# A change to a kernel

A Trainium2 kernel in raw Bass. Each change is traced through the code before it is run; then its result is given, and at the end why.

## The reference

~~~python
import jax, jax.numpy as jnp
from jax import lax
import numpy as np
D_MODEL = 1024
BATCH = 1
SEQ = 512
DEPTH = 1
GLA_HEADS = 4
GLA_QK = D_MODEL // 2
GLA_V = D_MODEL
GLA_DK = GLA_QK // GLA_HEADS
GLA_DV = GLA_V // GLA_HEADS
GLA_LOWRANK = 16
GLA_LOGIT_NORM = 16.0
HGRN_EXPAND = 128
HGRN_HEADS = D_MODEL // HGRN_EXPAND
HGRN_K = D_MODEL
HGRN_V = D_MODEL
HGRN_DV = HGRN_V // HGRN_HEADS
D_FF = ((8 * D_MODEL // 3 + 255) // 256) * 256
CONV_W = 3
CHUNK = 64
EPS = 1e-6
IN_SIZES = (GLA_QK, GLA_QK, GLA_V, GLA_V, GLA_LOWRANK,
            HGRN_K, HGRN_K, HGRN_V, HGRN_V, D_MODEL, D_MODEL)
D_IN = sum(IN_SIZES)
kernel_name = "hybrid_gla_hgrn2_convffn_adaln"
def rmsnorm(x, w):
    x32 = x.astype(jnp.float32)
    return x32 * lax.rsqrt(jnp.mean(x32 * x32, axis=-1, keepdims=True) + EPS) * w.astype(jnp.float32)
def chunk_gated_linear_attn(q, k, v, log_g, scale):
    B, T, H, dk = q.shape
    dv = v.shape[-1]
    N = T // CHUNK
    def blk(t):
        return t.astype(jnp.float32).reshape(B, N, CHUNK, H, t.shape[-1]).transpose(0, 3, 1, 2, 4)
    q, k, v, log_g = blk(q) * scale, blk(k), blk(v), blk(log_g)
    b = jnp.cumsum(log_g, axis=3)
    b_ref = b[..., CHUNK // 2 - 1:CHUNK // 2, :]
    b_last = b[..., -1:, :]
    causal = jnp.tril(jnp.ones((CHUNK, CHUNK), dtype=bool))
    scores = jnp.einsum('bhnik,bhnjk->bhnij', q * jnp.exp(b - b_ref), k * jnp.exp(b_ref - b))
    scores = jnp.where(causal, scores, 0.0)
    o_intra = jnp.einsum('bhnij,bhnjv->bhniv', scores, v)
    chunk_state = jnp.einsum('bhnjk,bhnjv->bhnkv', k * jnp.exp(b_last - b), v)
    chunk_decay = jnp.exp(b_last[..., 0, :])
    def step(S, inp):
        d, u = inp
        return d[..., None] * S + u, S
    _, S_prev = lax.scan(step, jnp.zeros((B, H, dk, dv), jnp.float32),
                         (jnp.moveaxis(chunk_decay, 2, 0), jnp.moveaxis(chunk_state, 2, 0)))
    S_prev = jnp.moveaxis(S_prev, 0, 2)
    o_inter = jnp.einsum('bhnik,bhnkv->bhniv', q * jnp.exp(b), S_prev)
    return (o_intra + o_inter).transpose(0, 2, 3, 1, 4).reshape(B, T, H, dv)
def token_mixer(h, w_in, w_gk2, b_gk2, gla_norm_w, lb, hgrn_norm_w, w_out):
    B, T, _ = h.shape
    proj = h @ w_in
    idx = np.cumsum(np.array(IN_SIZES))[:-1].tolist()
    gq, gk, gv, gg, glr, hq, hf, hi, hg, ma, mb = jnp.split(proj, idx, axis=-1)
    def heads(t, n):
        return t.reshape(B, T, n, t.shape[-1] // n)
    log_alpha = jax.nn.log_sigmoid((glr @ w_gk2 + b_gk2).astype(jnp.float32)) / GLA_LOGIT_NORM
    o_a = chunk_gated_linear_attn(heads(gq, GLA_HEADS), heads(gk, GLA_HEADS), heads(gv, GLA_HEADS),
                                  heads(log_alpha, GLA_HEADS), GLA_DK ** -0.5)
    y_a = (rmsnorm(o_a, gla_norm_w) * jax.nn.silu(heads(gg, GLA_HEADS))).reshape(B, T, GLA_V)
    sf = jax.nn.sigmoid(hf.astype(jnp.float32))
    f = lb + (1.0 - lb) * sf
    key = (1.0 - lb) * jax.nn.sigmoid(-hf.astype(jnp.float32))
    o_b = chunk_gated_linear_attn(heads(jax.nn.silu(hq), HGRN_HEADS), heads(key, HGRN_HEADS),
                                  heads(hi, HGRN_HEADS), heads(jnp.log(f), HGRN_HEADS), HGRN_EXPAND ** -0.5)
    y_b = (rmsnorm(o_b, hgrn_norm_w) * jax.nn.silu(heads(hg, HGRN_HEADS))).reshape(B, T, HGRN_V)
    merged = jax.nn.sigmoid(ma) * y_a + jax.nn.sigmoid(mb) * y_b
    return merged @ w_out
def conv_ffn(h, w_up, conv_w, conv_b, w_down):
    u = h @ w_up
    u = lax.conv_general_dilated(u, conv_w[:, None, :].astype(u.dtype), window_strides=(1,),
                                 padding=[(CONV_W - 1, 0)],
                                 dimension_numbers=('NWC', 'WIO', 'NWC'),
                                 feature_group_count=2 * D_FF) + conv_b
    gate, up = jnp.split(u, 2, axis=-1)
    return (jax.nn.silu(gate) * up) @ w_down
def setup_inputs(seed: int = 0) -> dict:
    key = jax.random.key(seed)
    ks = jax.random.split(key, 20)
    def nrm(k, shape, scale):
        return jax.random.normal(k, shape, jnp.float32) * scale
    return {
        "x": nrm(ks[0], (BATCH, SEQ, D_MODEL), 1.0),
        "c": nrm(ks[1], (BATCH, D_MODEL), 1.0),
        "w_ada": nrm(ks[2], (DEPTH, D_MODEL, 6 * D_MODEL), 0.5 * D_MODEL ** -0.5),
        "b_ada": nrm(ks[3], (DEPTH, 6 * D_MODEL), 0.02),
        "norm_mix_w": 1.0 + nrm(ks[4], (DEPTH, D_MODEL), 0.02),
        "w_in": nrm(ks[5], (DEPTH, D_MODEL, D_IN), D_MODEL ** -0.5),
        "w_gk2": nrm(ks[6], (DEPTH, GLA_LOWRANK, GLA_QK), GLA_LOWRANK ** -0.5),
        "b_gk2": nrm(ks[7], (DEPTH, GLA_QK), 0.1),
        "gla_norm_w": 1.0 + nrm(ks[8], (DEPTH, GLA_DV), 0.02),
        "hgrn_lb": nrm(ks[9], (DEPTH + 1, HGRN_K), 0.1),
        "hgrn_norm_w": 1.0 + nrm(ks[10], (DEPTH, HGRN_DV), 0.02),
        "w_out": nrm(ks[11], (DEPTH, D_MODEL, D_MODEL), D_MODEL ** -0.5),
        "norm_ffn_w": 1.0 + nrm(ks[12], (DEPTH, D_MODEL), 0.02),
        "w_up": nrm(ks[13], (DEPTH, D_MODEL, 2 * D_FF), D_MODEL ** -0.5),
        "conv_w": nrm(ks[14], (DEPTH, CONV_W, 2 * D_FF), CONV_W ** -0.5),
        "conv_b": nrm(ks[15], (DEPTH, 2 * D_FF), 0.02),
        "w_down": nrm(ks[16], (DEPTH, D_FF, D_MODEL), D_FF ** -0.5),
        "final_norm_w": 1.0 + nrm(ks[17], (D_MODEL,), 0.02),
    }
def reference(x, c, w_ada, b_ada, norm_mix_w, w_in, w_gk2, b_gk2, gla_norm_w, hgrn_lb,
              hgrn_norm_w, w_out, norm_ffn_w, w_up, conv_w, conv_b, w_down, final_norm_w):
    out_dtype = x.dtype
    lb_all = jnp.cumsum(jax.nn.softmax(hgrn_lb.astype(jnp.float32), axis=0), axis=0)
    c_act = jax.nn.silu(c.astype(jnp.float32))
    h_res = x
    for l in range(DEPTH):
        ada = c_act @ w_ada[l] + b_ada[l]
        sh_a, sc_a, g_a, sh_f, sc_f, g_f = [t[:, None, :] for t in jnp.split(ada, 6, axis=-1)]
        h = rmsnorm(h_res, norm_mix_w[l]) * (1.0 + sc_a) + sh_a
        h_res = h_res + g_a * token_mixer(h, w_in[l], w_gk2[l], b_gk2[l], gla_norm_w[l],
                                          lb_all[l], hgrn_norm_w[l], w_out[l])
        h = rmsnorm(h_res, norm_ffn_w[l]) * (1.0 + sc_f) + sh_f
        h_res = h_res + g_f * conv_ffn(h, w_up[l], conv_w[l], conv_b[l], w_down[l])
    return rmsnorm(h_res, final_norm_w).astype(out_dtype)
_drawn_inputs = setup_inputs
def setup_inputs(seed=0):
    import zlib
    import numpy as np
    out = dict(_drawn_inputs(seed))
    spreads = {}
    factors = {'b_ada': 2.736,
     'norm_mix_w': 8.0,
     'w_gk2': 2.728,
     'b_gk2': 8.0,
     'gla_norm_w': 27.145,
     'hgrn_lb': 8.0,
     'hgrn_norm_w': 22.985,
     'norm_ffn_w': 22.748,
     'conv_b': 21.99,
     'final_norm_w': 8.503}
    for name, (base, spread) in spreads.items():
        noise = np.random.default_rng([zlib.crc32(name.encode()), seed]).standard_normal(out[name].shape)
        drawn = base * np.exp(spread * noise) if base else spread * noise
        out[name] = __import__('jax').numpy.asarray(drawn.astype(out[name].dtype))
    for name, factor in factors.items():
        out[name] = (out[name] * factor).astype(out[name].dtype)
    return out
~~~

## The kernel

This version passes the check below. Parts that the changes do not touch are left out, as marked.

~~~python
from contextlib import ExitStack
import concourse.bass as bass
from concourse import mybir
F32 = mybir.dt.float32
F32R = mybir.dt.float32r
BF16 = mybir.dt.bfloat16
U32 = mybir.dt.uint32
ALU = mybir.AluOpType
ACT = mybir.ActivationFunctionType
P = 128
D = 1024
T = 512
KT = D // P
TT = T // P
# ... lines 15 to 24 left out
EPS = 1e-6
# ... lines 26 to 28 left out
HF, HI, HG, MA, MB = (HQ + i * D for i in range(1, 6))
# ... lines 30 to 36 left out
U_OUT = U_MIX + GROUPS * NU
U_UP = U_OUT + KT
U_DOWN = U_UP + 2 * FT
# ... lines 40 to 45 left out
B_PROJ, B_MISC, B_STATE, B_O = 0, 2, 4, 6
V_BANKS = (0, 1, 4, 5)
OUT_BANKS = (0, 1, 4, 5)
TAKE_AFTER = (0, 1, 3, 5)
# ... lines 50 to 89 left out
def build(nc, x, c, w_ada, b_ada, norm_mix_w, w_in, w_gk2, b_gk2, gla_norm_w, hgrn_lb, hgrn_norm_w,
          w_out, norm_ffn_w, w_up, conv_w, conv_b, w_down, final_norm_w, out):
    ctx = ExitStack()
    with ctx:
# ... lines 94 to 109 left out
        cols = sb("cols", [P, 64])
        eps_c, one_c = cols[:, 0:1], cols[:, 1:2]
        c_act = cols[:, 2:10]
        a_mix = cols[:, 10:18]
        lb, omlb = cols[:, 18:26], cols[:, 26:34]
        a_ffn = cols[:, 34:42]
        ssq, rst = cols[:, 45:49], cols[:, 49:53]
        qscale = cols[:, 53:54]
        frs = cols[:, 54:58]
# ... lines 119 to 132 left out
        x_tok = si("x_tok", [P, TT, D])
# ... lines 134 to 143 left out
        ada_w = sm("ada_w", [P, 2, D])
        ada_acc = sm("ada_acc", [P, D])
# ... lines 146 to 171 left out
        hres_tok = sf("hres_tok", [P, TT, D])
        conv = sf("conv", [P, 6, T])
        n_tmp = sf("n_tmp", [P, 2, T])
        rn2 = sf("rn2", [P, T])
        fw_b = sf("fw_b", [P, D])
        p0_hi = sf("p0_hi", [P, T], F32R)
        p0_lo = sf("p0_lo", [P, T], F32R)
        gf_b = sf("gf_b", [P, D])
        gf_dram = nc.dram_tensor("gf_dram", [D], F32, kind="Internal").ap()
        xT_dram = nc.dram_tensor("xT_saved_dram", [P, KT, T], F32, kind="Internal").ap()
        ps = ctx.enter_context(nc.psum_tensor("ps", [P, 8, T], F32))
# ... lines 183 to 266 left out
        ss2_done = sem("ss2_done")
        ha_made = sem("ha_made")
        rn2_step = sem("rn2_step")
        a_ffn_made = sem("a_ffn_made")
        n_made = sem("n_made")
        n_hi_made = sem("n_hi_made")
        n_lo_made = sem("n_lo_made")
# ... lines 274 to 307 left out
        def _(sp):
# ... lines 309 to 311 left out
            for i in range(PIECES):
                if i >= 2:
                    sp.wait_ge(ada0_summed, i - 1)
                for a in range(2):
                    c0 = a * D + 2 * i * P
# ... lines 317 to 326 left out
            def ada_loads(g, ms):
                for m in ms:
# ... lines 329 to 332 left out
                    sp.dma_start(ada_w[:, m % 2], wada_v[:, m, bass.ds(g * D + 2 * D, D)]
# ... lines 334 to 354 left out
            for j in range(KT):
                load(U_OUT + j, wout_v[:, :, j * P:(j + 1) * P], U_OUT + j - RAW + 1)
                if j == 5:
# ... lines 358 to 362 left out
                    sp.dma_start(fw_b[:], final_norm_w.rearrange("(a d) -> a d", a=1).to_broadcast([P, D])
                                 ).then_inc(fw_in, 16)
                if j == 7:
                    sp.wait_ge(gf_saved, 16)
                    sp.dma_start(gf_b[:], gf_dram.rearrange("(a d) -> a d", a=1).to_broadcast([P, D])
                                 ).then_inc(gf_in, 16)
            with sp.Fori(0, 7) as r:
                for m in range(6):
                    u = U_UP + m
                    load(u, wup_v[:, :, bass.ds(r * 3 * P + (m // 2) * P + (m % 2) * D_FF, P)],
                         r * 6 + u - RAW + 1)
            for m in range(2):
                u = U_UP + 42 + m
# ... lines 376 to 392 left out
        def _(pool):
# ... lines 394 to 415 left out
            def times_q(g, h, q):
                s = h % 2
                pool.wait_ge(exp_made, g * 15 + 5 * h + 4)
                pool.tensor_tensor(qs[:, s], qs[:, s], q, ALU.mult).then_inc(qq_made, 1)
                pool.wait_ge(exp_made, g * 15 + 5 * h + 5)
                pool.tensor_tensor(qe[:, s], qe[:, s], q, ALU.mult).then_inc(qq_made, 1)
            def gate_mul(g, j):
                n = S_A + j if j < TT else S_B + j - TT
                pool.wait_ge(taken_act, g * N_ACT + act_count(n))
                pool.tensor_tensor(sg[:, j % 2, 0:2 * P], sg[:, j % 2, 0:2 * P], sg[:, j % 2, 2 * P:T], ALU.mult
# ... lines 426 to 428 left out
                pool.tensor_tensor(gate[:, j], gate[:, j], sg[:, j % 2, 0:2 * P], ALU.mult).then_inc(gated, 1)
            def both(g, t):
                pool.wait_ge(y_made, g * 3 * TT + TT + 2 * t + 2)
                pool.tensor_tensor(gate[:, t], gate[:, t], gate[:, TT + t], ALU.add).then_inc(summed, 1)
# ... lines 433 to 450 left out
            with pool.Fori(0, 7) as r:
                for q in range(3):
                    pool.wait_ge(gate_made, r * 3 + q + 1)
                    pool.wait_ge(conv_made, r * 6 + 2 * q + 2)
                    pool.tensor_tensor(prod[:, bass.ds(r * 3 + q, 1), :].rearrange("p a t -> p (a t)"),
                                       conv[:, 2 * q], conv[:, 2 * q + 1], ALU.mult).then_inc(prod_made, 1)
            pool.wait_ge(gate_made, 22)
            pool.wait_ge(conv_made, 44)
            pool.tensor_tensor(prod[:, 21], conv[:, 0], conv[:, 1], ALU.mult).then_inc(prod_made, 1)
        @block.scalar
        def _(act):
# ... lines 462 to 484 left out
            act.activation(cols[:, 62:63], one_c, ACT.Sigmoid).then_inc(start_act, 1)
            act.wait_ge(c_turned, 1)
            act.activation(c_act, ps[:, 1, 0:KT], ACT.Sigmoid).then_inc(start_act, 1)
            act.activation(cols[:, 61:62], one_c, ACT.Sqrt).then_inc(start_act, 1)
# ... lines 489 to 499 left out
            act.activation(rst[:, :], rst[:, :], ACT.Sqrt).then_inc(start_act, 1)
# ... lines 501 to 515 left out
            for k in range(KT):
                act.wait_ge(xs_made, k + 1)
                act.activation(h_hi[:, k], xs[:, k % 2], ACT.Identity, bias=ada[:, k:k + 1]).then_inc(h_hi_made, 1)
                act.activation(h_full[:, k], xs[:, k % 2], ACT.Identity, bias=ada[:, k:k + 1]
# ... lines 520 to 525 left out
            act.activation(lbt[:, 1:3].rearrange("p a k -> p (a k)"), lbt[:, 1:3].rearrange("p a k -> p (a k)"),
                           ACT.Exp).then_inc(start_act, 1)
            act.wait_ge(lr_done, 1)
            act.activation(lrT[:, :], ps[:, B_MISC], ACT.Copy).then_inc(lr_taken, 1)
            def exps(g, h, inv):
# ... lines 531 to 536 left out
                act.activation(kp[:, s], d_last[:, s], ACT.Exp, scale=-inv).then_inc(exp_made, 1)
                act.activation(decay[:, h], bcum[:, s, CHUNK - 1::CHUNK], ACT.Exp, scale=inv).then_inc(exp_made, 1)
                act.activation(ks[:, s], d_ref[:, s], ACT.Exp, scale=-inv).then_inc(exp_made, 1)
                act.activation(qs[:, s], d_ref[:, s], ACT.Exp, scale=inv).then_inc(exp_made, 1)
                act.activation(qe[:, s], bcum[:, s], ACT.Exp, scale=inv).then_inc(exp_made, 1)
            def softplus(g):
# ... lines 543 to 545 left out
                act.activation(lg[:, 1], lg[:, 1], ACT.Exp, scale=-1.0).then_inc(soft_step, 1)
                act.wait_ge(soft_step, g * 3 + 2)
                act.activation(lg[:, 1], lg[:, 1], ACT.Ln, bias=one_c).then_inc(soft_step, 1)
# ... lines 549 to 561 left out
            def hgrn_rms(g):
# ... lines 563 to 570 left out
                act.activation(cols[:, 62:63], one_c, ACT.Sigmoid)
            def root(g, i, a, b, dv):
                act.wait_ge(sq_made, g * 12 + b)
                act.wait_ge(y_made, g * 12)
                act.activation(rn[:, a:b], rms[:, a:b], ACT.Ln, bias=eps_c, scale=SCALE2 / dv).then_inc(rms_made, 1)
                act.wait_ge(rms_made, g * 2 + i + 1)
                act.activation(rn[:, a:b], rn[:, a:b], ACT.Exp, scale=-0.5).then_inc(rn_made, 1)
# ... lines 578 to 591 left out
            def group(g, first, last):
                v0 = 0 if first else 2
                q0 = 4 if first else 0
                for n in range(NU):
# ... lines 596 to 599 left out
                    if n == 8:
                        for i in range(2):
                            act.wait_ge(sig_made, g * 4 + i + 1)
                            act.activation(lg[:, i], lg[:, i], ACT.Ln, bias=lb[:, bass.ds(g * 2 + i, 1)],
                                           scale=omlb[:, bass.ds(g * 2 + i, 1)]).then_inc(ln_made, 1)
# ... lines 605 to 607 left out
                    if n == 11:
                        exps(g, 2, 1.0)
                    for m in (HI_AT_FIRST if first else HI_AT).get(n, ()):
                        split_hi_g(g, m)
                    if n == 3 and not first:
                        take_merged(g - 1)
                    if n == 12:
                        take_kT(g, 1)
                        take_kT(g, 2)
                    if n == 13:
                        gla_rms(g)
                    if n == 16:
                        hgrn_rms(g)
                    if last and n == 17:
                        merged_hi_early()
                    act.wait_ge(proj_done, g * NU + U_MIX + n + 1)
                    bank = ps[:, V_BANKS[n] if first and n < 4 else B_PROJ + (U_MIX + n) % 2]
                    if v0 <= n < v0 + 4:
                        act.activation(v[:, n - v0], bank, ACT.Copy).then_inc(taken_act, 1)
                    elif n == q0:
                        act.wait_ge(qq_made, g * 6)
                        act.activation(qry[:, 1], bank, ACT.Copy).then_inc(taken_act, 1)
                    elif n == q0 + 1:
                        act.wait_ge(kk_made, g * 6)
                        act.activation(key[:, 1], bank, ACT.Copy).then_inc(taken_act, 1)
                    elif n in (6, 7):
                        i = n - 6
                        if i == 0:
                            act.wait_ge(la_made, g + 1)
                            act.wait_ge(scan_made, g * 3 + 1)
                        else:
                            act.wait_ge(kk_made, g * 6 + 2)
                        act.activation(lg[:, i], bank, ACT.Sigmoid).then_inc(sig_made, 1)
                        act.activation(key[:, i], bank, ACT.Sigmoid, scale=-1.0).then_inc(taken_act, 1)
                    elif S_HQ <= n < S_B:
                        act.wait_ge(qq_made, g * 6 + 2)
                        act.activation(qry[:, n - S_HQ], bank, ACT.Sigmoid).then_inc(sig_made, 1)
                    else:
                        j = n - S_A if n < S_HQ else n - S_B + TT
                        if last and n == NU - 1:
                            merged_hi_late(0, 2)
                        if not first or j >= 2:
                            act.wait_ge(gated, g * 2 * TT + j - 1)
                        act.activation(sg[:, j % 2], bank, ACT.Sigmoid).then_inc(taken_act, 1)
            group(0, True, False)
            with act.Fori(1, GROUPS - 1) as g:
                group(g, False, False)
            group(GROUPS - 1, False, True)
            merged_hi_late(2, 6)
            def split_u(u):
                split_hi(u, 16 * raw_count(u), u - 5)
            split_hi(U_OUT + 2, 16 * raw_count(U_OUT + 2), U_OUT)
            split_hi(U_OUT + 3, 16 * raw_count(U_OUT + 3), U_OUT)
            act.wait_ge(mt_done, GROUPS * TT)
            for k in (6, 7):
# ... lines 663 to 669 stand in the diff
                    act.wait_ge(sq2_summed, j - 2)
                act.activation(n_tmp[:, j % 2] if j else rn2[:], hres[:, j], ACT.Square).then_inc(sq2_made, 1)
                act.wait_ge(a_ffn_made, 1)
                act.activation(prod[:, KT + j], hres[:, j], ACT.Copy, scale=a_ffn[:, j:j + 1]).then_inc(ha_made, 1)
# ... lines 674 to 682 stand in the diff
                               ).then_inc(n_hi_made, 1)
            split_u(U_UP + 4)
            split_u(U_UP + 5)
            def conv_unit(r, m):
                u = U_UP + m
                if not (isinstance(r, int) and m < 2):
                    split_hi(u + AHEAD, (r * 2 + raw_count(u + AHEAD)) * 16, r * 6 + u + AHEAD - 5)
                ch = r * 3 + (m // 2) + (m % 2) * FT
                act.wait_ge(proj_done, r * 6 + u + 1)
                act.activation(conv[:, m], ps[:, m], ACT.Identity, bias=vecs[:, bass.ds(ch + V_CONVB, 1)],
                               scale=vecs[:, bass.ds(ch + V_TAP2, 1)]).then_inc(conv_a, 1)
            def silu_unit(r, m):
                act.wait_ge(conv_made, r * 6 + m + 1)
                act.activation(conv[:, m], conv[:, m], ACT.Silu).then_inc(gate_made, 1)
            for m in range(6):
                conv_unit(0, m)
                if m % 2:
                    silu_unit(0, m - 1)
            with act.Fori(1, 7) as r:
                for m in range(6):
                    act.wait_ge(prod_made, r * 3 + m // 2 - 2)
                    conv_unit(r, m)
                    if m % 2:
                        silu_unit(r, m - 1)
            def prod_hi(r, f, free, dst=None):
                act.wait_ge(prod_made, r * 6 + f + 1)
                act.wait_ge(proj_done, free)
                act.activation(dst if dst is not None else h_hi[:, f % 6], prod[:, bass.ds(r * 6 + f, 1), :].rearrange("p a t -> p (a t)"),
                               ACT.Copy).then_inc(p_hi_made, 1)
            act.wait_ge(prod_made, 19)
            for m in range(2):
                u = U_UP + 42 + m
                split_hi(u + AHEAD, 16 * raw_count(u + AHEAD), u + AHEAD - 5)
                if m == 1:
                    prod_hi(0, 0, 0, p0_hi[:])
                act.wait_ge(proj_done, u + 1)
                ch = 21 + m * FT
                act.activation(conv[:, m], ps[:, m], ACT.Identity, bias=vecs[:, V_CONVB + ch:V_CONVB + ch + 1],
                               scale=vecs[:, V_TAP2 + ch:V_TAP2 + ch + 1]).then_inc(conv_a, 1)
            act.wait_ge(conv_made, 43)
            act.activation(conv[:, 0], conv[:, 0], ACT.Silu).then_inc(gate_made, 1)
            for f in range(1, AHEAD):
                prod_hi(0, f, U_DOWN)
            with act.Fori(0, 3) as r:
                for m in range(6):
                    u = U_DOWN + m + AHEAD
                    split_hi(u, (r * 2 + raw_count(u)) * 16, r * 6 + u - 5)
                    prod_hi(r, m + AHEAD, r * 6 + max(u - 5, U_DOWN))
            act.activation(cols[:, 62:63], one_c, ACT.Sqrt).then_inc(start_act, 1)
            for t in range(TT):
                for half in range(2):
                    act.wait_ge(fin_step, 4 * t + 2 * half + 2)
                    act.activation(prod[:, half], hres_tok[:, t, half * T:(half + 1) * T], ACT.Square,
                                   accum_out=fss[:, 2 * t + half:2 * t + half + 1]).then_inc(fsq_made, 1)
                act.wait_ge(frs_made, 2 * t + 2)
                act.activation(frs[:, t:t + 1], frs[:, t:t + 1], ACT.Sqrt, scale=float(D)).then_inc(fsq_made, 1)
                act.wait_ge(fsq_made, 3 * t + 3)
                if t < TT - 1:
                    act.wait_ge(fin_weighed, 2 * t + 2)
                    weighed = prod[:, 4 + 2 * t:6 + 2 * t].rearrange("p a b -> p (a b)")
                    act.activation(weighed, weighed, ACT.Copy, scale=frs[:, t:t + 1]
                                   ).then_inc(fin_made, 1)
                else:
                    act.wait_ge(fin_weighed, 2 * t + 1)
                    act.activation(prod[:, 4 + 2 * t], prod[:, 4 + 2 * t], ACT.Copy, scale=frs[:, t:t + 1]
                                   ).then_inc(fin_last_act, 1)
        @block.vector
        def _(dve):
# ... lines 751 to 757 left out
            dve.memset(cols[:, 0:1], EPS).then_inc(cols_made, 1)
            dve.memset(cols[:, 1:2], 1.0).then_inc(cols_made, 1)
            dve.memset(qscale, float(SCALE2) ** 0.5).then_inc(cols_made, 1)
            dve.wait_ge(start_act, 2)
            dve.tensor_tensor(c_act, ps[:, 1, 0:KT], c_act, ALU.mult).then_inc(start_dve, 1)
            dve.wait_ge(start_dve, 1)
            dve.tensor_copy(c_rep[:], c_act.unsqueeze(2).to_broadcast([P, KT, 32])).then_inc(c_rep_made, 1)
            def ada0_finish(i):
# ... lines 766 to 769 left out
                dve.tensor_tensor(part(ada[:, 0:16]),
                                  ps[:, 3, 0:P].rearrange("p (a b c) -> p a b c", b=2, c=32)[:, :, :, 0],
                                  part(vecs[:, V_BADA:V_BADA + 16]), ALU.add).then_inc(ada0_made, 1)
                dve.wait_ge(ada0_made, 2 * i + 1)
                dve.scalar_tensor_tensor(out=a_mix[:, k0:k0 + 2], in0=ada[:, 8 + k0:10 + k0], scalar=1.0,
                                         in1=vecs[:, V_NMIX + k0:V_NMIX + k0 + 2],
                                         op0=ALU.add, op1=ALU.mult).then_inc(ada0_made, 1)
                dve.wait_ge(ada0_made, 2 * i + 2)
            def x_scaled(k):
# ... lines 779 to 781 left out
                dve.scalar_tensor_tensor(out=xs[:, k % 2], in0=xT[:, k], scalar=a_mix[:, k:k + 1], in1=rb[:],
                                         op0=ALU.mult, op1=ALU.mult).then_inc(xs_made, 1)
            def h_rest(k):
                dve.wait_ge(h_hi_made, k + 1)
                dve.scalar_tensor_tensor(out=h_lo[:, k], in0=xs[:, k % 2], scalar=ada[:, k:k + 1],
                                         in1=h_hi[:, k].bitcast(F32), op0=ALU.add, op1=ALU.subtract
# ... lines 788 to 793 left out
            for t in range(TT):
                if t == TT - 1:
                    dve.wait_ge(start_act, 7)
                    dve.tensor_scalar(rst, ssq, 1.0 / D, EPS, ALU.mult, ALU.add).then_inc(start_dve, 1)
                    dve.wait_ge(start_dve, 2)
                    dve.reciprocal(rst, rst).then_inc(start_dve, 1)
# ... lines 800 to 803 left out
            for t in range(TT):
                dve.tensor_scalar(h_full[:, 7, t * P:(t + 1) * P], ident[:], rst[:, t:t + 1], None,
                                  ALU.mult).then_inc(rdiag_made, 1)
# ... lines 807 to 832 left out
            dve.tensor_tensor(lbt[:, 3], lbt[:, 1], lbt[:, 2], ALU.add).then_inc(start_dve, 1)
            dve.wait_ge(start_dve, 7)
            dve.reciprocal(lbt[:, 4], lbt[:, 3]).then_inc(start_dve, 1)
            dve.wait_ge(start_dve, 8)
            dve.tensor_tensor(lb, lbt[:, 1], lbt[:, 4], ALU.mult).then_inc(start_dve, 1)
            dve.wait_ge(start_dve, 9)
            dve.tensor_scalar(omlb, lb, -1.0, 1.0, ALU.mult, ALU.add).then_inc(start_dve, 1)
            dve.wait_ge(gk2_in, 4 * 16)
            def decays(g, h, b):
# ... lines 842 to 846 left out
                dve.tensor_tensor_scan(bcum[:, b], scan_mask[:], src, 0.0, ALU.mult, ALU.add).then_inc(scan_made, 1)
# ... lines 848 to 852 left out
            def times_k(g, h):
                s = h % 2
                for i, e in enumerate((kp, ks)):
                    dve.wait_ge(exp_made, g * 15 + 5 * h + (1, 3)[i])
                    if h == 0:
                        ins = dve.tensor_tensor(e[:, s], e[:, s], key[:, 1], ALU.mult)
                    else:
                        ins = dve.scalar_tensor_tensor(out=e[:, s], in0=key[:, h - 1],
                                                       scalar=omlb[:, bass.ds(g * 2 + (h - 1), 1)], in1=e[:, s],
                                                       op0=ALU.mult, op1=ALU.mult)
                    ins.then_inc(kk_made, 1)
            def mask_scores(g, h):
# ... lines 865 to 867 left out
                dve.memset(cols[:, 63:64], 0.0)
                dve.copy_predicated(sT[:, h % 2], causal[:].bitcast(U32).unsqueeze(1).to_broadcast([P, TT, P]),
                                    ps[:, MISC_S[h]].rearrange("p (t i) -> p t i", i=P)).then_inc(sT_made, 1)
            def states(g, w):
# ... lines 872 to 874 left out
                for i in range(NCH - 1):
# ... lines 876 to 880 left out
                    else:
                        dve.wait_ge(state_made, g * GROUP_STATES + 7 * w + i)
                        ins = dve.scalar_tensor_tensor(out=state[:, i, side], in0=state[:, i - 1, side],
                                                       scalar=decay[:, w, i:i + 1], in1=u,
                                                       op0=ALU.mult, op1=ALU.add)
                    ins.then_inc(state_made, 1)
            def silu(g, i):
                dve.wait_ge(sig_made, g * 4 + 2 + i + 1)
                dve.tensor_tensor(qry[:, i], ps[:, B_PROJ + (U_MIX + S_HQ + i) % 2], qry[:, i], ALU.mult
                                  ).then_inc(taken_dve, 1)
            def weigh(g, n):
                dve.wait_ge(taken_act, g * N_ACT + act_count(n))
                bank = ps[:, B_PROJ + (U_MIX + n) % 2, 0:2 * P]
                if n < S_HQ:
                    dve.wait_ge(mt_done, g * TT)
                    ins = dve.tensor_tensor(gate[:, n - S_A], bank, gnw_b[:], ALU.mult)
                else:
                    dve.wait_ge(summed, g * TT)
                    ins = dve.tensor_tensor(gate[:, TT + n - S_B].rearrange("p (a b) -> p a b", b=P),
                                            bank.rearrange("p (a b) -> p a b", b=P),
                                            hnw_b[:].unsqueeze(1).to_broadcast([P, 2, P]), ALU.mult)
                ins.then_inc(taken_dve, 1)
            def gla_y(g, t):
                dve.wait_ge(rn_made, g * 2 + 1)
                dve.wait_ge(gated, g * 2 * TT + t + 1)
                dve.scalar_tensor_tensor(out=gate[:, t], in0=ps[:, B_O + t // 2, (t % 2) * 2 * P:(t % 2 + 1) * 2 * P],
                                         scalar=rn[:, t:t + 1], in1=gate[:, t], op0=ALU.mult, op1=ALU.mult
                                         ).then_inc(y_made, 1)
            def hgrn_y(g, t):
                dve.wait_ge(rn_made, g * 2 + 2)
                dve.wait_ge(gated, g * 2 * TT + TT + t + 1)
                for w in range(2):
                    i = TT * (w + 1) + t
                    part = gate[:, TT + t, w * P:(w + 1) * P]
                    dve.scalar_tensor_tensor(out=part, in0=ps[:, O_B[t], w * P:(w + 1) * P], scalar=rn[:, i:i + 1],
                                             in1=part, op0=ALU.mult, op1=ALU.mult).then_inc(y_made, 1)
            def ada_rows(g, m):
                dve.wait_ge(ada_in[m % 2], (g * 4 + m // 2 + 1) * 16)
                if m == 0:
                    dve.wait_ge(ada_summed, g)
                    ins = dve.tensor_scalar(ada_acc[:], ada_w[:, 0], c_act[:, 0:1], None, ALU.mult)
                else:
                    dve.wait_ge(ada_used, g * KT + m)
                    ins = dve.scalar_tensor_tensor(out=ada_acc[:], in0=ada_w[:, m % 2], scalar=c_act[:, m:m + 1],
                                                   in1=ada_acc[:], op0=ALU.mult, op1=ALU.add)
                ins.then_inc(ada_used, 1)
            def gla_z(g):
                dve.wait_ge(z_done, g + 1)
                dve.tensor_scalar(lg[:, 0], ps[:, MISC_Z], vecs[:, bass.ds(g + V_BGK, 1)], None, ALU.add
# ... lines 930 to 940 left out
            def group(g, first, last):
# ... lines 942 to 946 left out
                for n in range(NU):
# ... lines 948 to 962 left out
                    if first and n == 7:
                        dve.wait_ge(nw_in, 32)
                        for w_b in (gnw_b, hnw_b):
                            dve.tensor_scalar(w_b[:], w_b[:], qscale, None, ALU.mult).then_inc(nw_made, 1)
                        dve.wait_ge(nw_made, 2)
                    if n == (6 if first else 5):
                        dve.wait_ge(taken_act, g * N_ACT + act_count(5 if first else 1))
                        times_k(g, 0)
                    if n == 8:
                        mask_scores(g, 0)
                    if n == 9:
                        decays(g, 1, 1)
                    if n == 10:
                        decays(g, 2, 0)
                    if n == 11:
                        times_k(g, 1)
                        times_k(g, 2)
                    if n == 14:
                        states(g, 2)
                        for t in range(TT):
                            gla_y(g, t)
                    rows_at = ADA_ROWS_FIRST if first else ADA_ROWS
                    if n in rows_at:
                        ada_rows(g, rows_at.index(n))
                    if n == 17:
                        dve.wait_ge(ada_summed, g + 1)
                        dve.tensor_tensor(ada[:, bass.ds(g * 8 + 16, 8)], ps[:, B_STATE + 1, 3 * P:3 * P + 8],
                                          vecs[:, bass.ds(g * 8 + V_BADA + 16, 8)], ALU.add).then_inc(ada_made, 1)
                    if last and n == NU - 1:
                        for k in range(6):
                            dve.wait_ge(m_hi_made, k + 1)
                            dve.tensor_tensor(h_lo[:, k, 0:EARLY], merged[:, k, 0:EARLY],
                                              h_hi[:, k, 0:EARLY].bitcast(F32), ALU.subtract).then_inc(m_lo_made, 1)
                        merged_lo_late(0, 2, 7)
                    if S_HQ <= n < S_B:
                        silu(g, n - S_HQ)
                    elif n >= S_A:
                        weigh(g, n)
                    if n == 16:
                        for t in range(TT - 1):
                            hgrn_y(g, t)
            group(0, True, False)
            with dve.Fori(1, GROUPS - 1) as g:
                group(g, False, False)
            group(GROUPS - 1, False, True)
            merged_lo_late(2, 6, 8)
            hgrn_y(GROUPS - 1, TT - 1)
            split_lo(U_OUT + 2, U_OUT + 3)
            split_lo(U_OUT + 3, U_OUT + 4)
            for k in (6, 7):
                dve.wait_ge(m_hi_made, k + 3)
                dve.tensor_tensor(h_lo[:, k], ps[:, B_STATE + k - 6], h_hi[:, k].bitcast(F32), ALU.subtract
                                  ).then_inc(m_lo_made, 1)
            split_lo(U_OUT + 4, U_OUT + 5)
            split_lo(U_OUT + 5, U_OUT + 6)
            dve.wait_ge(ada_made, GROUPS)
            dve.scalar_tensor_tensor(out=a_ffn, in0=ada[:, 32:40], scalar=1.0, in1=vecs[:, V_NFFN:V_NFFN + 8],
                                     op0=ALU.add, op1=ALU.mult).then_inc(a_ffn_made, 1)
            dve.wait_ge(xT_back, 16)
            def take_token_major(t):
                dve.wait_ge(ht_done, t + 1)
                dve.tensor_copy(hres_tok[:, t].rearrange("p (a b) -> p a b", a=2),
                                ps[:, B_O - 2 * (t % 2):B_O - 2 * (t % 2) + 2]).then_inc(ht_made, 1)
            for j in range(KT):
                dve.wait_ge(proj_done, U_OUT + max(j, 1) + 1)
                dve.scalar_tensor_tensor(out=hres[:, j], in0=ps[:, OUT_BANKS[j % 4]],
                                         scalar=ada[:, 16 + j:17 + j], in1=hres[:, j],
                                         op0=ALU.mult, op1=ALU.add).then_inc(hres_made, 1)
                if j >= 2:
                    dve.wait_ge(sq2_made, j)
                    if j >= 3:
# ... lines 1034 to 1039 stand in the diff
                if k >= 2:
                    dve.wait_ge(n_lo_made, k - 1)
                dve.tensor_tensor(n_tmp[:, k % 2], prod[:, KT + k], rn2[:], ALU.mult).then_inc(n_made, 1)
            n_scaled(0)
            for k in range(KT):
                if k < KT - 1:
                    n_scaled(k + 1)
                dve.wait_ge(n_hi_made, k + 1)
# ... lines 1048 to 1055 stand in the diff
                ch = r * 3 + (m // 2) + (m % 2) * FT if end is None else end + (m % 2) * FT
                dve.wait_ge(conv_a, r * 6 + b + 1)
                dve.scalar_tensor_tensor(out=conv[:, m, 1:T], in0=ps[:, m, 0:T - 1],
                                         scalar=vecs[:, bass.ds(ch + V_TAP1, 1)], in1=conv[:, m, 1:T],
                                         op0=ALU.mult, op1=ALU.add).then_inc(conv_b_, 1)
                dve.wait_ge(conv_b_, r * 6 + b + 1)
                dve.scalar_tensor_tensor(out=conv[:, m, 2:T], in0=ps[:, m, 0:T - 2],
                                         scalar=vecs[:, bass.ds(ch + V_TAP0, 1)], in1=conv[:, m, 2:T],
                                         op0=ALU.mult, op1=ALU.add).then_inc(conv_made, 1)
            def up_round(r, first):
                for m in range(6):
                    u = U_UP + m + AHEAD
                    if not (first and m < 2):
                        split_lo(u, r * 6 + u + 1)
                    taps(r, m, m, None)
            up_round(0, True)
            with dve.Fori(1, 7) as r:
                up_round(r, False)
            def prod_lo(r, f, lo=None, hi=None):
                dve.wait_ge(p_hi_made, r * 6 + f + 1)
                if lo is None:
                    lo, hi = h_lo[:, f % 6], h_hi[:, f % 6]
                dve.tensor_tensor(lo, prod[:, bass.ds(r * 6 + f, 1), :].rearrange("p a t -> p (a t)"),
                                  hi.bitcast(F32), ALU.subtract).then_inc(p_lo_made, 1)
            for m in range(2):
                u = U_UP + 42 + m + AHEAD
                split_lo(u, u + 1)
                if m == 1:
                    prod_lo(0, 0, p0_lo[:], p0_hi[:])
                taps(0, m, 42 + m, 21)
            for f in range(1, AHEAD):
                prod_lo(0, f)
            with dve.Fori(0, 3) as r:
                for m in range(6):
                    u = U_DOWN + m + AHEAD
                    split_lo(u, r * 6 + u + 1)
                    prod_lo(r, m + AHEAD)
            dve.wait_ge(gf_in, 16)
            dve.wait_ge(fw_in, 16)
            dve.wait_ge(ht_made, TT)
            for t in range(TT):
                for half in range(2):
                    d = slice(half * T, (half + 1) * T)
                    y = prod[:, 2 + half]
                    i = 4 * t + 2 * half
                    dve.wait_ge(y_done, 2 * t + half + 1)
                    dve.tensor_tensor(y, ps[:, 2 * t + half], gf_b[:, d], ALU.mult).then_inc(fin_step, 1)
                    dve.wait_ge(fin_step, i + 1)
                    dve.tensor_tensor(hres_tok[:, t, d], hres_tok[:, t, d], y, ALU.add).then_inc(fin_step, 1)
                    dve.wait_ge(fin_step, i + 2)
                    dve.tensor_tensor(prod[:, 4 + 2 * t + half], hres_tok[:, t, d], fw_b[:, d], ALU.mult
                                      ).then_inc(fin_weighed, 1)
                dve.wait_ge(fsq_made, 3 * t + 2)
                dve.tensor_scalar(frs[:, t:t + 1], fss[:, 2 * t:2 * t + 1], fss[:, 2 * t + 1:2 * t + 2], EPS * D,
                                  ALU.add, ALU.add).then_inc(frs_made, 1)
                dve.wait_ge(frs_made, 2 * t + 1)
                dve.reciprocal(frs[:, t:t + 1], frs[:, t:t + 1]).then_inc(frs_made, 1)
            dve.wait_ge(fin_weighed, 2 * TT)
            dve.wait_ge(fsq_made, 3 * TT)
            dve.tensor_scalar(prod[:, 5 + 2 * t], prod[:, 5 + 2 * t], frs[:, t:t + 1], None, ALU.mult
                              ).then_inc(fin_last_dve, 1)
        @block.tensor
        def _(pe):
# ... lines 1119 to 1167 left out
            def low_rank_part(half):
                for k in range(4 * half, 4 * half + 4):
                    pe.wait_ge(h_full_made, k + 1)
                    j = 32 * (k % 4)
                    last = pe.matmul(ps[j:j + 32, B_MISC], w_lr[:, k], h_full[:, k], start=half == 0, stop=half == 1)
# ... lines 1173 to 1293 left out
                        low_rank(g)
                        merged_turn(g - 1)
                    if n == 7:
                        pe.wait_ge(z_made, g + 1)
                        turn(g, 0)
                        score(g, 0)
                    if n == 8:
                        chunk_states(g, 0)
                    if n == 10:
                        outputs(g, (0,))
                    if n == 11:
                        pe.wait_ge(kT_made, g * 3 + 1)
                        turn(g, 1)
                        pe.wait_ge(sT_made, g * 3 + 1)
                        turn(g, 2)
                    if n == 12:
                        chunk_states(g, 1)
                    if n == 13:
                        chunk_states(g, 2)
                    if n == 14:
                        pe.wait_ge(kT_made, g * 3 + 3)
                        score(g, 1)
                        score(g, 2)
                    if n == 15:
                        outputs(g, (1, 2))
                    if n == 16:
                        pe.wait_ge(ada_used, g * KT + KT)
                        pe.wait_ge(state_made, g * GROUP_STATES + 21)
                        for m in range(KT):
                            last = pe.matmul(ps[:, B_STATE + 1, 3 * P + m:3 * P + m + 1], ada_acc[:, m * P:(m + 1) * P],
                                             ones[:, 0:1], start=True, stop=True)
                        last.then_inc(ada_summed, 1)
            group(0, True)
            with pe.Fori(1, GROUPS) as g:
                group(g, False)
            def interleaved(u0, banks, ready, counts, between):
                pe.wait_ge(lo_made, u0 + len(banks))
                for k in range(KT):
                    if k in (2, 4):
                        between(k)
                    pe.wait_ge(ready, counts[k])
                    for i, bank in enumerate(banks):
                        s = slot(u0 + i)
                        last = three(ps[:, bank], [((w_hi[:, s, k], w_lo[:, s, k]), (h_hi[:, k], h_lo[:, k]))],
                                     start=k == 0, stop=k == KT - 1)
                        if k == KT - 1:
                            last.then_inc(proj_done, 1)
            pe.wait_ge(taken_act, GROUPS * N_ACT)
            pe.wait_ge(taken_dve, GROUPS * N_DVE)
            interleaved(U_OUT, OUT_BANKS[:2], m_lo_made, M_LO, lambda k: merged_turn(GROUPS - 1) if k == 4 else None)
            for j in range(2, KT):
                pe.wait_ge(lo_made, U_OUT + j + 1)
                if j >= 4:
                    pe.wait_ge(hres_made, j - 3)
                unit(U_OUT + j, OUT_BANKS[j % 4]).then_inc(proj_done, 1)
# ... lines 1349 to 1355 stand in the diff
                for k in range(KT):
                    last = pe.transpose(ps[:, B_O - 2 * (t % 2) + k // 4, (k % 4) * P:(k % 4 + 1) * P],
                                        hres[:, k, t * P:(t + 1) * P], ident[:])
                last.then_inc(ht_done, 1)
# ... lines 1360 to 1374 stand in the diff
            with pe.Fori(1, 7) as r:
                for m in range(6):
                    pe.wait_ge(conv_made, r * 6 + m - 5)
                    up_unit(r, m, m).then_inc(proj_done, 1)
            for m in range(2):
                pe.wait_ge(conv_made, 42 + m - 5)
                up_unit(0, m, 42 + m).then_inc(proj_done, 1)
            def down(a_hi, a_lo, u, t, half, start=False, stop=False):
                s = slot(u)
                tok = slice(t * P, (t + 1) * P)
                cols_ = slice(4 * half, 4 * half + 4)
                return three(ps[:, 2 * t + half].rearrange("p (a b) -> p a b", b=P),
                             [((a_hi[:, tok], a_lo[:, tok]),
                               (w_hi[:, s, cols_], w_lo[:, s, cols_]))], start=start, stop=stop)
            pe.wait_ge(ht_made, TT)
            pe.wait_ge(lo_made, U_DOWN + 1)
            pe.wait_ge(p_lo_made, 1)
            pe.wait_ge(conv_made, 42)
            for t in (3, 1, 2, 0):
                if t == 0:
                    pe.wait_ge(conv_made, 2 * FT)
                for half in range(2):
                    last = down(p0_hi, p0_lo, U_DOWN, t, half, start=True)
            last.then_inc(proj_done, 1)
            def down_unit(r, m):
                pe.wait_ge(lo_made, r * 6 + U_DOWN + m + 1)
                pe.wait_ge(p_lo_made, r * 6 + m + 1)
                for t in range(TT):
                    for half in range(2):
                        last = down(h_hi[:, m % 6], h_lo[:, m % 6], U_DOWN + m, t, half)
                last.then_inc(proj_done, 1)
            with pe.Fori(0, 2) as r:
                for m in range(1, 7):
                    down_unit(r, m)
            for f in range(13, LAST):
                down_unit(0, f)
            pe.wait_ge(lo_made, U_END)
            pe.wait_ge(p_lo_made, FT)
            for t in range(TT):
                for half in range(2):
                    for f in range(LAST, FT):
                        last = down(h_hi[:, f % 6], h_lo[:, f % 6], U_DOWN + f, t, half, stop=f == FT - 1)
                    last.then_inc(y_done, 1)
_INS = ["x", "c", "w_ada", "b_ada", "norm_mix_w", "w_in", "w_gk2", "b_gk2", "gla_norm_w", "hgrn_lb",
        "hgrn_norm_w", "w_out", "norm_ffn_w", "w_up", "conv_w", "conv_b", "w_down", "final_norm_w"]
def kernel(**inputs):
    import numpy as np
    import concourse.bacc as bacc
    from concourse.bass_utils import run_bass_kernel_spmd as run
    nc = bacc.Bacc("TRN2", target_bir_lowering=False, num_devices=1)
    arrays, args = {}, []
    for name in _INS:
        a = np.ascontiguousarray(inputs[name])
        arrays[f"in_{name}_dram"] = a
        args.append(nc.dram_tensor(f"in_{name}_dram", a.shape, mybir.dt.from_np(a.dtype), kind="ExternalInput").ap())
    out = nc.dram_tensor("out_dram", (1, T, D), F32, kind="ExternalOutput").ap()
# ... lines 1431 to 1433 left out
~~~

## The check

Each version is built for the chip and then run in the instruction-level simulator with its race detector on. The run must end, and the outputs must be finite and agree with the reference within bounds. A version can fail by a data race, a semaphore race, a deadlock, NaN or inf, wrong values, a read of memory that it has not written, or a refusal by the build. The simulator fills memory that was never written with NaN and refuses most reads of bytes that still belong to an earlier tile.

## Change 1, to the kernel above

~~~diff
--- before.py
+++ after.py
@@ -663,7 +663,7 @@
                 act.activation(h_hi[:, k], ps[:, B_STATE + k - 6], ACT.Copy).then_inc(m_hi_made, 1)
             split_hi(U_OUT + 4, 16 * raw_count(U_OUT + 4), U_OUT)
             split_hi(U_OUT + 5, 16 * raw_count(U_OUT + 5), U_OUT)
-            act.activation(cols[:, 62:63], one_c, ACT.Ln).then_inc(start_act, 1)
+            act.activation(cols[:, 62:63], one_c, ACT.Sqrt).then_inc(start_act, 1)
             for j in range(KT):
                 act.wait_ge(hres_made, j + 1)
                 if j >= 3:
@@ -674,9 +674,7 @@
                 if 1 <= j < KT - 1:
                     split_u(U_OUT + j + 5)
             act.wait_ge(ss2_done, 1)
-            act.activation(rn2[:], ps[:, B_MISC], ACT.Ln, bias=eps_c, scale=1.0 / D).then_inc(rn2_step, 1)
-            act.wait_ge(rn2_step, 1)
-            act.activation(rn2[:], rn2[:], ACT.Exp, scale=-0.5).then_inc(rn2_step, 1)
+            act.activation(rn2[:], ps[:, B_MISC], ACT.Sqrt, bias=eps_c, scale=1.0 / D).then_inc(rn2_step, 1)
             for k in range(KT):
                 act.wait_ge(n_made, k + 1)
                 act.activation(h_hi[:, k], n_tmp[:, k % 2], ACT.Identity, bias=ada[:, 24 + k:25 + k]
@@ -1034,6 +1032,10 @@
                         dve.wait_ge(sq2_summed, j - 2)
                     dve.tensor_tensor(rn2[:], rn2[:], n_tmp[:, (j - 1) % 2], ALU.add).then_inc(sq2_summed, 1)
                     split_lo(U_OUT + j + 4, U_OUT + j + 5)
+            for t in range(TT - 1):
+                take_token_major(t)
+            dve.wait_ge(rn2_step, 1)
+            dve.reciprocal(rn2[:], rn2[:]).then_inc(rn2_step, 1)
             dve.wait_ge(rn2_step, 2)
             dve.wait_ge(ha_made, KT)
             def n_scaled(k):
@@ -1048,8 +1050,8 @@
                 dve.scalar_tensor_tensor(out=h_lo[:, k], in0=n_tmp[:, k % 2], scalar=ada[:, 24 + k:25 + k],
                                          in1=h_hi[:, k].bitcast(F32), op0=ALU.add, op1=ALU.subtract
                                          ).then_inc(n_lo_made, 1)
-                if k in TAKE_AFTER:
-                    take_token_major(TAKE_AFTER.index(k))
+                if k == 1:
+                    take_token_major(TT - 1)
             split_lo(U_UP + 4, U_UP + 5)
             split_lo(U_UP + 5, U_UP + 6)
             def taps(r, m, b, end):
@@ -1349,7 +1351,7 @@
             def token_major(t):
                 if t == 0:
                     pe.wait_ge(y_made, 12 * GROUPS)
-                if t == 1:
+                if t < 2:
                     pe.wait_ge(hres_made, KT)
                 if t >= 2:
                     pe.wait_ge(ht_made, t - 1)
@@ -1360,15 +1362,16 @@
             pe.wait_ge(sq2_summed, KT - 2)
             pe.wait_ge(sT_made, 3 * GROUPS)
             pe.matmul(ps[:, B_MISC], ones[:], rn2[:], start=True, stop=False)
+            token_major(0)
             pe.wait_ge(sq2_made, KT)
             pe.matmul(ps[:, B_MISC], ones[:], n_tmp[:, (KT - 1) % 2], start=False, stop=True).then_inc(ss2_done, 1)
-            for t in range(2):
+            for t in range(1, TT):
                 token_major(t)
             def up_unit(r, m, b):
                 pe.wait_ge(lo_made, r * 6 + U_UP + b + 1)
                 return unit(U_UP + m, m)
             pe.wait_ge(rn2_step, 1)
-            interleaved(U_UP, range(4), n_lo_made, range(1, KT + 1), lambda k: token_major(1 + k // 2))
+            interleaved(U_UP, range(4), n_lo_made, range(1, KT + 1), lambda k: None)
             pe.wait_ge(ht_made, TT)
             for m in (4, 5):
                 up_unit(0, m, m).then_inc(proj_done, 1)
~~~

### Trace

1. Hunks in order.
 - ACT warm-up into `cols[:, 62:63]`: `Ln` becomes `Sqrt`; it still increments `start_act` once.
 - ACT: `Ln` then `Exp` on `rn2` become one `Sqrt` from `ps[:, B_MISC]` (bank 2). One ACT wait and one ACT increment of `rn2_step` go.
 - DVE: after the `hres` loop, `take_token_major(0..2)`, then `wait_ge(rn2_step, 1)` and an in-place reciprocal of `rn2` that increments `rn2_step`.
 - DVE: the takes at k in `TAKE_AFTER` become one take of t=3 at k==1.
 - PE: `token_major(0)` also waits `hres_made` KT.
 - PE: `token_major(0)` sits between the two `B_MISC` matmuls; t=1..3 follow them; `interleaved(U_UP, ...)` gets an empty `between`.

2. Warm-up. Is a `start_act` count lost? One increment replaces one, so later counts hold. Column 62 is scratch, written in printed code only by ACT. The `Sqrt` reads `one_c`, as the earlier uses do. A different table set changes only when a load occurs; by the Trainium skill (ScalarE: Activation LUTs) the back end places a load before every activation that needs one. Nothing numeric rests on this line.

3. Value of `rn2`. Before: exp(-0.5·ln(ss/D+eps)). Now: `Sqrt` with `bias=eps_c, scale=1.0 / D` gives sqrt(ss/D+eps), and the DVE reciprocal gives 1/sqrt. `n_scaled` multiplies by `rn2`, so the reciprocal form is the needed one. The operands are fp32 [128,512]: one 2 KiB bank in, SBUF out. The argument is at least eps. The skill measures sqrt at up to 58 ULP over [1,2), which is small beside fp32 tolerances and comparable with the exp it replaces.

4. `rn2` accesses. Writers: ACT `Square` for j=0, DVE adds for j=2..7 (six, `sq2_summed` 1..6), ACT `Sqrt`, DVE reciprocal. PE reads `rn2` in the first matmul after `sq2_summed` KT-2 = 6. ACT overwrites it after `ss2_done` 1, which is attached to the second matmul; matmuls complete in program order, so the first read is over. Between them now stand eight transposes, also on PE and also in order. DVE waits `rn2_step` 1, then writes; it waits `rn2_step` 2 before `n_scaled(0)` reads. The same-engine read after write therefore has a semaphore wait, which the skill requires.

5. `rn2_step` counts. Can a wait be met by a different increment? ACT makes the only first increment; DVE's second is issued behind `wait_ge(rn2_step, 1)`. So 1 always means ACT and 2 always means both. PE's `wait_ge(rn2_step, 1)` guards bank 2 before `interleaved(U_UP, range(4))`: value 1 comes from the completed `Sqrt`, the last reader of bank 2. Under the old code the `Ln` did that job. The DVE reciprocal touches no PSUM. Closed for the semaphore and the bank.

6. `n_tmp`. `n_scaled(0)` and `n_scaled(1)` write both halves. `n_tmp[1]` was read by the second matmul; `ss2_done`, the ACT `Sqrt` and `rn2_step` order that. `n_tmp[0]` (j=6) was read by DVE's own add at j=7, whose `sq2_summed` 6 PE waits for before the matmuls, so `ss2_done`, the ACT `Sqrt` and `rn2_step` order that too. The `n_lo_made` wait for k>=2 is unchanged.

7. Accumulation in bank 2. Does `token_major(0)` disturb the open group? It writes `B_O - 2*(t % 2) + k // 4`: for t=0 banks 6 and 7, for t=1 banks 4 and 5, for t=2 banks 6, 7, for t=3 banks 4, 5. The `has_written` clear of a start covers its own bank only, so bank 2's partial sum keeps its bits, and the second matmul with `start=False` adds.

8. Banks 6, 7 at t=0. The last readers are `gla_y` and `hgrn_y` as far as printed; `wait_ge(y_made, 12 * GROUPS)` remains. The transposes read all `hres[:, k]`; `hres_made` 8 is now waited for. Dropping to `t < 2` loses nothing for t=1, whose banks 4, 5 are `OUT_BANKS` entries last read by the j=6, 7 `hres` operations.

9. Transpose reuse. t=2 waits `ht_made` 1: take(0) has read 6 and 7. t=3 waits `ht_made` 2: take(1) has read 4 and 5. Take(t) waits `ht_done` t+1. While DVE reads 6, 7 for t=0, PE writes bank 2 and then 4, 5; while DVE reads 4, 5 for t=1, PE may write 6, 7. Take(2) on 6, 7 may overlap t=3 on 4, 5, and take(3) on 4, 5 may overlap the up units on 0..3. ACT's `Sqrt` reads bank 2 while PE is in 4..7. No shared bank. Units 4 and 5 wait `ht_made` TT, which includes take(3).

10. Is there a cycle of waits? DVE reaches take(0) after its j=7 trip, needing `sq2_made` 7 and `hres_made` from itself. PE's first matmul needs `sq2_summed` 6, made in that trip. `token_major(0)` needs `hres_made` 8, made earlier in the same trip. PE then waits `sq2_made` 8: ACT's j=7 needs `hres_made` 8 and `sq2_summed` 5, neither behind a take. ACT's `split_u` at j=6 concerns U_OUT+11 and passes U_OUT+6 as its free count; all U_OUT units precede on PE. PE issues `ss2_done`, t=1, t=2 (needs take 0), t=3 (needs take 1). DVE's take(2) needs t=2 only. ACT's `Sqrt` needs only `ss2_done`. DVE then does the reciprocal.

11. The norm loop. DVE k=0: `n_scaled(1)`, `n_hi_made` 1, h_lo. k=1: `n_scaled(2)` needs `n_lo_made` 1, then h_lo, then take(3), needing `ht_done` 4, issued by PE before `interleaved`. PE there waits `lo_made` U_UP+4: the DVE trip j=7 split U_OUT+11 = U_UP+3, so it is met before the takes. Middle trip k=4 and last k=7 have no take now. `ht_made` reaches 4 = TT for PE and for the final DVE wait. No cycle in printed lines.

12. Earlier writes to `hres_tok`. This is an `sf` buffer and may share bytes with `sm` or `si` buffers; the layout lines are left out. Take(0) now lacks the former `rn2_step` 2 and `ha_made` 8. Who could still use older contents? PE's mixer reads precede `ht_done` 1. ACT's precede its squares, and DVE waited `sq2_made` 7. Pool's `both` work feeds `summed`, needed for the merged transposes, which PE issues before it completes the first two out units. `ada_w` loads were consumed by `ada_rows`. `n_tmp`, `rn2` are `sf` buffers already being written in this phase. No open reader is visible.

13. `hres` is still read by PE for t=3, now earlier than before, and no printed instruction overwrites it. `TAKE_AFTER` is merely unused.

14. Weighing. No certain or possible fault was found. The riskiest new access is the earlier DVE write of `hres_tok` at take(0), closed by `dve.wait_ge(ht_done, t + 1)` behind `pe.wait_ge(hres_made, KT)`; next is bank 2, closed by `pe.wait_ge(rn2_step, 1)`. The residual doubt is the unseen overlay. The forecast is a pass.

Verdict before the run: it passes the check (chance of passing: 88 in 100).

### Result

The version passed the check.

## Why change 1 passed

A near version produced NaN or inf:

~~~text
NonfiniteError: dt.float32@hres_tok_set:[[4096, 128], [1, 512]]_acted has 52286 nonfinite elements, 79.7821044921875%
~~~

From that version to this one:

~~~diff
--- before.py
+++ after.py
@@ -664,4 +664,5 @@
             split_hi(U_OUT + 4, 16 * raw_count(U_OUT + 4), U_OUT)
             split_hi(U_OUT + 5, 16 * raw_count(U_OUT + 5), U_OUT)
+            act.activation(cols[:, 62:63], one_c, ACT.Sqrt).then_inc(start_act, 1)
             for j in range(KT):
                 act.wait_ge(hres_made, j + 1)
@@ -669,8 +670,10 @@
                     act.wait_ge(sq2_summed, j - 2)
                 act.activation(n_tmp[:, j % 2] if j else rn2[:], hres[:, j], ACT.Square).then_inc(sq2_made, 1)
-                act.wait_ge(a_ffn_made, 2)
+                act.wait_ge(a_ffn_made, 1)
                 act.activation(prod[:, KT + j], hres[:, j], ACT.Copy, scale=a_ffn[:, j:j + 1]).then_inc(ha_made, 1)
                 if 1 <= j < KT - 1:
                     split_u(U_OUT + j + 5)
+            act.wait_ge(ss2_done, 1)
+            act.activation(rn2[:], ps[:, B_MISC], ACT.Sqrt, bias=eps_c, scale=1.0 / D).then_inc(rn2_step, 1)
             for k in range(KT):
                 act.wait_ge(n_made, k + 1)
@@ -1014,6 +1017,4 @@
             dve.scalar_tensor_tensor(out=a_ffn, in0=ada[:, 32:40], scalar=1.0, in1=vecs[:, V_NFFN:V_NFFN + 8],
                                      op0=ALU.add, op1=ALU.mult).then_inc(a_ffn_made, 1)
-            dve.wait_ge(a_ffn_made, 1)
-            dve.tensor_scalar(a_ffn, a_ffn, float(D) ** 0.5, None, ALU.mult).then_inc(a_ffn_made, 1)
             dve.wait_ge(xT_back, 16)
             def take_token_major(t):
@@ -1034,7 +1035,7 @@
             for t in range(TT - 1):
                 take_token_major(t)
-            dve.wait_ge(ss2_done, 1)
-            dve.tensor_scalar(rn2[:], ps[:, B_MISC], EPS * D, -0.5, ALU.add, ALU.mult).then_inc(rn2_step, 1)
             dve.wait_ge(rn2_step, 1)
+            dve.reciprocal(rn2[:], rn2[:]).then_inc(rn2_step, 1)
+            dve.wait_ge(rn2_step, 2)
             dve.wait_ge(ha_made, KT)
             def n_scaled(k):
~~~

The easiest place to break is the value left in `rn2`. PE sums the squares of `hres` into `ps[:, B_MISC]`. ACT writes sqrt(sum/D + eps) with `ACT.Sqrt, bias=eps_c, scale=1.0 / D`, and `dve.reciprocal(rn2[:], rn2[:])` turns that into the factor that `n_scaled` multiplies by. `dve.wait_ge(rn2_step, 1)` and `dve.wait_ge(rn2_step, 2)` order the three accesses.

The near version had neither root nor reciprocal. Its `tensor_scalar(rn2[:], ps[:, B_MISC], EPS * D, -0.5, ALU.add, ALU.mult)` gives -0.5·(sum + EPS·D). The -0.5 stands where an exponent would, but the operation multiplies. The extra `float(D) ** 0.5` on `a_ffn`, a factor of 32, suits a power of -0.5 of the sum. So `rn2` grew with the sum where it should shrink as its inverse root. The gated product, roughly quadratic in the normalised input, magnified this.

The message names an ACT result on `hres_tok`: 52286 of 128 × 512 = 65536 elements. Likely this is the final `Square`, overflowing fp32; the message does not name the instruction. The rule is arithmetic, from the code.

The trace in hindsight. The forecast was right. Step 3 decided it: root, then reciprocal, equals the old exp(-0.5·ln). Steps 4 and 5 close the order of the accesses. Step 12 rested on the left-out layout lines, and step 8 on readers "as far as printed". The pass settles both doubts for the simulator's schedule; a chip was not run.

To carry over. When an inverse root is rewritten, work out the formula from the ALU operations actually named, check that a -0.5 is an exponent and not a factor, and move any sqrt(D) weight scale together with it.
